# A change to a kernel

A Trainium2 kernel in raw Bass. Each change is traced through the code before it is run; then its result is given, and at the end why.

## The inputs

From the reference program:

~~~python
D_MODEL = 2048
BATCH = 1
SEQ = 2048
DEPTH = 1
CHUNK = 64
MEM_TOKENS = 256
MIX_WIDTH = D_MODEL
A_HEAD_DIM = 64
A_WIDTH = MIX_WIDTH // 2
A_HEADS = A_WIDTH // A_HEAD_DIM
A_KV_HEADS = max(1, A_HEADS // 8)
A_GROUP = A_HEADS // A_KV_HEADS
A_KV_WIDTH = A_KV_HEADS * A_HEAD_DIM
WINDOW = 128
WINDOW_CHUNKS = WINDOW // CHUNK
A_KEYS = WINDOW_CHUNKS * CHUNK
CONV_WIDTH = MIX_WIDTH // 4
CONV_TAPS = 3
MEM_HEADS = 4
MEM_WIDTH = MIX_WIDTH - A_WIDTH - CONV_WIDTH
MEM_HEAD_DIM = MEM_WIDTH // MEM_HEADS
N_BUCKETS = 32
MAX_DISTANCE = WINDOW
EPS = 1e-6
SPLIT_SIZES = (A_WIDTH, A_KV_WIDTH, A_KV_WIDTH, A_WIDTH,
               CONV_WIDTH, CONV_WIDTH, CONV_WIDTH, CONV_WIDTH,
               MEM_WIDTH, MEM_WIDTH)
IN_WIDTH = sum(SPLIT_SIZES)
kernel_name = "hymba_style_swa_sink_shortconv_memxattn_layer"
_drawn_inputs = setup_inputs
def setup_inputs(seed: int = 0) -> dict:
    key = jax.random.key(seed)
    ks = jax.random.split(key, 16)
    f32 = jnp.float32
    x = jax.random.normal(ks[0], (BATCH, SEQ, D_MODEL), f32)
    mem = jax.random.normal(ks[1], (BATCH, MEM_TOKENS, D_MODEL), f32)
    ln_gain = 1.0 + 0.02 * jax.random.normal(ks[2], (DEPTH, D_MODEL), f32)
    w_in = jax.random.normal(ks[3], (DEPTH, D_MODEL, IN_WIDTH), f32) * D_MODEL ** -0.5
    q_norm_a = 1.0 + 0.02 * jax.random.normal(ks[4], (DEPTH, A_HEAD_DIM), f32)
    k_norm_a = 1.0 + 0.02 * jax.random.normal(ks[5], (DEPTH, A_HEAD_DIM), f32)
    sinks = 0.5 * jax.random.normal(ks[6], (DEPTH, A_HEADS), f32)
    conv_w = jax.random.normal(ks[7], (DEPTH, CONV_TAPS, CONV_WIDTH), f32) * CONV_TAPS ** -0.5
    mem_ln_gain = 1.0 + 0.02 * jax.random.normal(ks[8], (DEPTH, D_MODEL), f32)
    w_mem_kv = jax.random.normal(ks[9], (DEPTH, D_MODEL, 2 * MEM_WIDTH), f32) * D_MODEL ** -0.5
    q_norm_m = 1.0 + 0.02 * jax.random.normal(ks[10], (DEPTH, MEM_HEAD_DIM), f32)
    k_norm_m = 1.0 + 0.02 * jax.random.normal(ks[11], (DEPTH, MEM_HEAD_DIM), f32)
    w_out = jax.random.normal(ks[12], (DEPTH, MIX_WIDTH, D_MODEL), f32) * MIX_WIDTH ** -0.5
    rel_bias = 0.5 * jax.random.normal(ks[13], (N_BUCKETS, A_HEADS), f32)
    return {"x": x, "mem": mem, "ln_gain": ln_gain, "w_in": w_in,
            "q_norm_a": q_norm_a, "k_norm_a": k_norm_a, "sinks": sinks, "conv_w": conv_w,
            "mem_ln_gain": mem_ln_gain, "w_mem_kv": w_mem_kv, "q_norm_m": q_norm_m,
            "k_norm_m": k_norm_m, "w_out": w_out, "rel_bias": rel_bias}
def setup_inputs(seed=0):
    import zlib
    import numpy as np
    out = dict(_drawn_inputs(seed))
    spreads = {}
    factors = {'ln_gain': 4.698,
     'q_norm_a': 57.51,
     'k_norm_a': 49.679,
     'sinks': 8.0,
     'mem_ln_gain': 41.3,
     'q_norm_m': 40.006,
     'k_norm_m': 40.375,
     'rel_bias': 8.0}
    for name, (base, spread) in spreads.items():
        noise = np.random.default_rng([zlib.crc32(name.encode()), seed]).standard_normal(out[name].shape)
        drawn = base * np.exp(spread * noise) if base else spread * noise
        out[name] = __import__('jax').numpy.asarray(drawn.astype(out[name].dtype))
    for name, factor in factors.items():
        out[name] = (out[name] * factor).astype(out[name].dtype)
    return out
~~~

## The kernel

This version passes the check below. Parts that the changes do not touch are left out, as marked.

~~~python
import itertools
import math
from contextlib import ExitStack
import numpy as np
import concourse.bass as bass
from concourse import mybir
F32 = mybir.dt.float32
F32R = mybir.dt.float32r
ALU = mybir.AluOpType
ACT = mybir.ActivationFunctionType
AX = mybir.AxisListType
P = 128
# ... lines 13 to 25 left out
TT = TOK // P
# ... lines 27 to 66 left out
CONV_FIRST_AT = 44
EDGES_AT = 8
CONV_UNIT = {45: 0, 47: 1}
CONV_AT = {49: (2, 3)}
LAST_SLOT = {}
_s = 0
for _j, _b in enumerate(BLOCKS):
    _s += KV_SLOTS if _b == "KV" else SB_SLOTS
    LAST_SLOT[_s - 1] = (_j, _b)
FIRST_TURNS = [[]] * 7 + [[0], [1, 2], [3, 4], [5, 6], [7, 8], [9], [10, 11], [12, 13], [14, 15]]
K_TURN_MEM = 12
FIRST_SQUARE_AT = (0, 2, 3, 4, 1, 5)
MEM_SQUARED = 5
FIRST_X_LOAD_AT = {0: 1, 1: 2, 2: 3}
BIAS_OUT_AT = 5
BIAS_IN_AT = 11
BIAS_LOADS = 8
VECS_AT = 1
MEM_PARTS = ((0, 4), (4, 8), (8, 16))
MEM_HIGH_AT = {1: (4, 5), 2: (6,), 3: (7,)}
FIRST_SCALE_AT = {3: (1,), 4: (2, 3)}
MEM_TURN_AT = {0: (2, 3), 1: (4, 5), 3: (6, 7)}
UNIT_TURNS = (3, 7)
ACT_QUADS = (0, 2, 3)
HIGH_QUADS = len(ACT_QUADS)
DVE_LOWS = (0, 3, 4, 5, 6, 7, 8)
LAST_RSQRT = 2 + TT
BIAS_AT = 3
MEM_GAIN, GAIN, TAPS, NORMS, VECS = 0, KT, 2 * KT, 2 * KT + 12, 2 * KT + 16
REL = KEYS + CHUNK - 1
ROW = REL + 1
PRODUCTS = (("A11", "B11"), ("S2", "T2"), ("A12", "B21"), ("S3", "T3"), ("S1", "T1"), ("A22", "T4"),
            ("S4", "B22"))
T_ROW = {"T1": 0, "T3": 1, "T4": 2, "T2": 3}
OPENS = (0, 1, 4)
HALF_K = KT // 2
PRODUCT_SLOTS = 4
PAIR_SLOTS = len(PRODUCTS) * PRODUCT_SLOTS
PAIRS = 8
GATE_COLUMNS = ((G_A, G_A + 512), (G_C, G_M))
OUT_SLOTS = PAIRS * PAIR_SLOTS
COMBINE_AT = {8: 1, 13: 2, 20: 4, 0: 6}
# ... lines 109 to 116 stand in the diff
X_LOAD_AT = {1: 0, 4: 1, 7: 2, 10: 3}
X_SQUARE_AT = {3: 0, 6: 1, 9: 2, 12: 3}
X_RSQRT_AT = {4: 0, 7: 1, 10: 2}
X_RSQRT_LATE_AT = {13: 3}
X_SCALE_AT = {5: 0, 8: 1, 10: 2, 14: 3}
X_FLIP_AT = {5: 0, 8: 1, 10: 2, 14: 3}
X_GAIN_AT = {6: 0, 9: 1, 13: 2, 15: 3}
H_STORE_AT = {7: 0, 10: 1, 15: 2, 16: 3}
H_LOAD_AT = {23: 1, 35: 0, 49: 3}
H_LOAD_POS = {1: 2}
H_SPLIT_AT = {47: (0, 1), 48: (2, 3, 4), 49: (5, 6, 7), 50: (8, 9), 51: (10, 11)}
H_SPLIT_NEXT = {0: (12, 13), 1: (14, 15)}
TOP_LOAD_AT = {35: 0}
TOP_LOAD_LATE = {2: 2, 3: 3}
LAST_LOAD_POS = {51: ("low", 0), 53: ("top", 1), 55: ("low", 2), 57: ("low", 1), 58: ("low", 3)}
HALF_LOAD_AT = {(0, 6): 0, (0, 12): 5, (0, 15): 4, (0, 18): 1, (0, 22): 2, (0, 26): 7, (1, 2): 6,
                (1, 6): 3}
X_HALF_LOAD_AT = {(2, 4): 0, (2, 6): 1, (2, 8): 2, (2, 23): 3, (3, 4): 4, (3, 6): 5, (3, 8): 6,
                  (3, 23): 7}
T_LOAD_AT = {7: 0, 11: 1, 18: 2, 24: 3, 29: 4, 33: 5, 38: 6, 43: 7}
T_SUM_AT = {8: (0, 0), 9: (0, 2), 15: (1, 0), 16: (1, 2), 19: (2, 0), 22: (2, 2), 25: (3, 0), 26: (3, 2),
            30: (4, 0), 31: (4, 2), 34: (5, 0), 35: (5, 2), 39: (6, 0), 40: (6, 2), 44: (7, 0),
            45: (7, 2)}
T_STORE_AT = {10: 0, 17: 1, 23: 2, 28: 3, 32: 4, 36: 5, 41: 6, 47: 7}
ROWS_STORE_AT = {36: 0}
ROWS_STORE_NEXT = {1: (1, 3, 2)}
ROWS_STORE_LATE = {4: 1, 5: 3, 6: 2}
def bucket_one_hot():
    rel = np.arange(REL) - (KEYS - 1)
    half, exact = BUCKETS // 2, BUCKETS // 4
    n = np.abs(rel)
    nf = np.maximum(n, 1).astype(np.float32)
    large = exact + (np.log(nf / np.float32(exact)) / np.float32(math.log(MAX_DISTANCE / exact))
                     * np.float32(half - exact)).astype(np.int32)
    bucket = np.where(rel > 0, half, 0) + np.where(n < exact, n, np.minimum(large, half - 1))
    return (np.arange(BUCKETS)[:, None] == bucket[None, :]).astype(np.float32)
def program(nc, x, mem, ln_gain, w_in, q_norm_a, k_norm_a, sinks, conv_w, mem_ln_gain, w_mem_kv,
            q_norm_m, k_norm_m, w_out, rel_bias, one_hot, gain_rows, bias_rows, q_rows,
            h_rows, half_rows, w_sums, out):
    x, mem, out = x[0], mem[0], out[0]
    w_in, w_mem_kv, w_out = w_in[0], w_mem_kv[0], w_out[0]
    ctx = ExitStack()
    with ctx:
# ... lines 160 to 163 left out
        def sem(name):
            return ctx.enter_context(nc.semaphore(name))
# ... lines 166 to 185 left out
        stage = sb("stage", [P, TT, 512])
# ... lines 187 to 195 left out
        p1 = xt[:, :].rearrange("p (t c) -> p t c", t=TT)
        u2 = nc.alloc_sbuf_tensor_at("u2", [P, TT, 512], F32, offset=vals_at)
        u3 = nc.alloc_sbuf_tensor_at("u3", [P, TT, 512], F32, offset=u3_at)
# ... lines 199 to 291 left out
        k_normed = sem("k_normed")
        k_turned = sem("k_turned")
        k_ready = sem("k_ready")
        mem_ready = sem("mem_ready")
        unmasked = sem("unmasked")
        q_squared = sem("q_squared")
        q_summed = sem("q_summed")
        q_meaned = sem("q_meaned")
        q_rstd = sem("q_rstd")
        scored = sem("scored")
        biased = sem("biased")
        masked = sem("masked")
        maxed = sem("maxed")
        shifted = sem("shifted")
        sink_ready = sem("sink_ready")
        exped = sem("exped")
        denom_ready = sem("denom_ready")
        inverted = sem("inverted")
        probs_ready = sem("probs_ready")
        turned = sem("turned")
        moved = [sem(f"moved{i}") for i in range(2)]
        probs_t_ready = sem("probs_t_ready")
        valued = sem("valued")
        o_ready = sem("o_ready")
        conv_first = sem("conv_first")
        conv_step = sem("conv_step")
        edge_step = sem("edge_step")
        silu_ready = sem("silu_ready")
        mixed = sem("mixed")
        rows_stored = sem("rows_stored")
        half_in = [sem(f"half_in{n}") for n in range(8)]
        x_gained = sem("x_gained")
        h_stored = sem("h_stored")
        h_in = [sem(f"h_in{n}") for n in range(4)]
        top_in = [sem(f"top_in{n}") for n in range(4)]
        low_in = [sem(f"low_in{n}") for n in range(4)]
        t_in = sem("t_in")
        t_step = sem("t_step")
        t_stored = sem("t_stored")
        s2_step = sem("s2_step")
        s_made = sem("s_made")
        a_hi_ready = sem("a_hi_ready")
        a_lo_ready = sem("a_lo_ready")
# ... lines 335 to 340 stand in the diff
        OUT_DONE = GROUPS * 3 * USES + MEM_DONE
        def lows_of(count):
            return 2 * count - sum(1 for n in DVE_LOWS if n < count)
        def first_low_stands(eng, count):
            eng.wait_ge(lo_ready, lows_of(count) + 1)
        def second_low_stands(eng, count):
            if count in DVE_LOWS:
                eng.wait_ge(dve_low, DVE_LOWS.index(count) + 1)
            else:
                eng.wait_ge(lo_ready, lows_of(count) + 2)
        def product_stands(eng, r, i, t):
            n = r * len(PRODUCTS) + i
            if t < 3:
                eng.wait_ge(dense_done, OUT_DONE + 3 * n + t + 1)
            else:
                eng.wait_ge(half_used, 2 * (OUT_BASE + PRODUCT_SLOTS * (n + 1)))
        def product_banks(r, i):
            one, other = (ps_s, ps_t, ps_z, ps_o), acc
            first = (one, other) if r % 2 == 0 else (other, one)
            return first[i % 2]
        def gating(r):
            return r % 4 < 2
        def nth_pair(r):
            return 2 * (r // 4) + r % 2
        def x_row(rows, k):
            return rows.rearrange("p (x k a) -> p k x a", k=4, a=32)[:, k % 4]
        def tiles4(buf, kq):
            return buf[:, 4 * kq:4 * kq + 4, :].rearrange("p b t -> p (b t)")
        def a_tile(r, which, k):
            if gating(r):
                return x_row(tiles4(x_top if which == "top" else x_low, k // 4), k)
            return (half_top if which == "top" else half_low)[:, k, :].rearrange(
                "p (x a) -> p x a", a=32)
        def in_32s(tile):
            return tile.rearrange("p (x a) -> p x a", a=32)
        def a_source(j, h):
            r, i, s = j // PAIR_SLOTS, j % PAIR_SLOTS // PRODUCT_SLOTS, j % PRODUCT_SLOTS
            k, name = 2 * k_order(r, i)[s] + h, PRODUCTS[i][0]
            if name in ("S3", "S1", "S4"):
                return in_32s(s_sum[:, h, :])
            which, at = {"A11": ("top", k), "A12": ("top", HALF_K + k), "S2": ("low", k),
                         "A22": ("low", HALF_K + k)}[name]
            return a_tile(r, which, at)
# ... lines 384 to 390 left out
        def buffer_free(eng, r, block):
            if r == 0:
                return
            if gating(r - 1):
                eng.wait_ge(mixed, 16 * nth_pair(r - 1) + MIXED_COUNT[block] + 4)
            else:
                eng.wait_ge(stored[block], 16 * nth_pair(r - 1) + 16)
        def reads_of(r):
            return sum(READS_A_PAIR - 4 * gating(n) for n in range(r))
        def reads_in(r, i):
            return 4 * (i - (gating(r) and i > 2))
        def gated_rows(r, block):
            top = block[1] == "1"
            quarter = 2 * (r % 2) + (block[2] == "2")
# ... lines 405 to 410 left out
        def out_block(r, token_half, column_half):
            row, col = (r // 4) * 1024 + 512 * token_half, (r % 2) * 1024 + 512 * column_half
            return slice(row, row + 512), slice(col, col + 512)
# ... lines 414 to 422 left out
        def q_blocks(kind):
            return slice(12, 16) if kind == 2 else slice(4 * kind, 4 * kind + 4)
# ... lines 425 to 428 left out
        def a_query(a, c, p):
            rows = slice(64 * (p // 2), 64 * (p // 2) + 64)
# ... lines 431 to 434 left out
        def h_fetch(eng, group, kq, to, landed):
            eng.dma_start(to.rearrange("p (x y) -> p x y", y=4 * 32),
                          h_rows[group, :, :, P * kq:P * kq + P].rearrange("x p y -> p x y")
                          ).then_inc(landed, 16)
        def regions_scored(eng, g, kq):
            if kq == 0:
                eng.wait_ge(scored, g * UNITS + 8)
            elif kq == 1:
                eng.wait_ge(scored, g * UNITS + LAST_LOCAL + 1)
            elif kq == 2:
# ... lines 445 to 471 left out
        def first_rows(tile):
            if tile < 2:
                return (xt if tile == 0 else stage[:, :, :].rearrange("p a b -> p (a b)"))[:, :] \
# ... lines 475 to 477 left out
        def mem_load(eng, part, tile):
            first, end = MEM_PARTS[part]
            eng.dma_start(first_rows(tile)[:, first:end, :], rows_in(mem, tile)[:, first:end, :]
                          ).then_inc(mem_in[2 * part + tile], 16)
        @block.sync
        def _(sp):
            def weights(slot_mod, count, first, src):
                if not first:
# ... lines 486 to 597 left out
        @block.gpsimd
        def _(pool):
# ... lines 600 to 617 left out
            def query_root(g, kind, part):
                cols = slice(16 * part, 16 * part + 16)
# ... lines 620 to 625 left out
            def t_sum(g, n, first):
                done = 4 * (SB_SLOTS * g + n)
                b11, b12, b21, b22 = (stage[:, c, :] for c in range(4))
                if first == 0:
                    pool.wait_ge(t_in, 32 * (SB_SLOTS * g + n + 1))
                    nc.gpsimd.tensor_tensor(b11, b12, b11, ALU.subtract).then_inc(t_step, 1)
                    nc.gpsimd.tensor_tensor(b12, b22, b12, ALU.subtract).then_inc(t_step, 1)
                else:
                    pool.wait_ge(t_step, done + 2)
                    nc.gpsimd.tensor_tensor(b22, b22, b11, ALU.subtract).then_inc(t_step, 1)
                    pool.wait_ge(t_step, done + 3)
                    nc.gpsimd.tensor_tensor(b21, b21, b22, ALU.subtract).then_inc(t_step, 1)
            def first_root(at):
                tile = FIRST_SQUARE_AT[at]
                rsqrt((mem_scale if tile < 2 else x_scale)[:, tile:tile + 1], x_mean[:, tile:tile + 1], 1,
                      x_meaned, at + 1, x_rstd)
            def x_item(tile):
                rsqrt(x_scale[:, 0:1], x_mean[:, 0:1], 1, x_meaned, tile + 1, x_rstd)
            low(0, 0)
            low(1, 1)
            for s in range(MEM_SLOTS):
                if s == LAST_RSQRT:
                    first_root(s - 1)
                low((s + 2) % 4, s + 2)
                if 0 < s < LAST_RSQRT:
                    first_root(s - 1)
                if s == SB_SLOTS:
                    rsqrt(k_scale[:, :], k_mean[:, :], 8, k_meaned, 1, k_rstd)
            for g in range(GROUPS):
                base = g * GROUP_SLOTS + MEM_SLOTS
                for s in range(GROUP_SLOTS):
                    if s in X_RSQRT_AT:
                        x_item(2 + TT + g * TT + X_RSQRT_AT[s])
                    low((s + 2) % 4, base + s + 2)
                    if g:
                        for k in H_SPLIT_NEXT.get(s, ()):
                            h_low(g - 1, k)
                    if s in X_RSQRT_LATE_AT:
                        x_item(2 + TT + g * TT + X_RSQRT_LATE_AT[s])
                    if g < GROUPS - 1:
                        for k in H_SPLIT_AT.get(s, ()):
                            h_low(g, k)
                    if s == KV_SLOTS:
                        rsqrt(k_scale[:, :], k_mean[:, :], 8, k_meaned, g + 2, k_rstd)
                    for kind, part in RSQRT_AT.get(s, ()):
# ... lines 671 to 681 stand in the diff
                if first == 0:
                    pool.wait_ge(half_in[quarter + 4 * (block[1] == "2")], 16 * (r // 4) + 16)
                for t in range(first, end):
                    pool.wait_ge(silu_ready, 16 * nth_pair(r) + MIXED_COUNT[block] + t + 1)
                    to = rows[:, 4 * quarter + t, :]
                    nc.gpsimd.tensor_tensor(to, gates[:, t, :], to, ALU.mult).then_inc(mixed, 1)
            for j in range(OUT_SLOTS):
                if j + 2 < OUT_SLOTS:
                    low((j + 2) % 4, OUT_BASE + j + 2)
                r, at = j // PAIR_SLOTS, j % PAIR_SLOTS
                if gating(r):
# ... lines 693 to 707 stand in the diff
                mem_load(act, 0, tile)
            for s in (exped, probs_t_ready, o_ready):
                act.sem_inc(s, 1)
            for b in (2, 3):
                act.sem_inc(bank_free[b], MEM_USES)
            def high(slot_mod, count, early_slot=False):
                act.wait_ge(raw_in[slot_mod], (count - slot_mod) * 4 + 16)
                for half in range(2):
                    if not early_slot:
                        act.wait_ge(half_used, 2 * (count - 2) + half + 1)
                    nc.scalar.activation(w_hi[:, 2 * (slot_mod % 2) + half, :],
                                         raw[:, slot_mod, HALF * half:HALF * half + HALF],
                                         ACT.Copy).then_inc(hi_ready, 1)
            def x_load(g, n):
                act.wait_ge(x_flipped, g * TT + max(n - 1, 0) + 1)
                if g == n == 0:
                    act.wait_ge(k_meaned, 1)
                if g and n == 0:
                    act.wait_ge(x_free, 8 + g * KT + 8)
                if n == 1:
                    act.wait_ge(rows_stored, 64 * g)
                row = (g + 1) % GROUPS * TOK + n * P
                act.dma_start(x_bufs[n % 2], x[row:row + P, :]).then_inc(x_in, 16)
            def first_x_load(tile):
                act.dma_start(first_rows(2 + tile), rows_in(x, tile)).then_inc(first_in[tile], 16)
            def first_square(at):
                tile = FIRST_SQUARE_AT[at]
                if tile < 2:
                    for part in range(len(MEM_PARTS)):
                        act.wait_ge(mem_in[2 * part + tile], 16)
                else:
                    act.wait_ge(first_in[tile - 2], 16)
                act.wait_ge(x_squares, at)
                nc.scalar.activation(squares[:, :].rearrange("p (k c) -> p k c", c=P),
                                     first_rows(tile), ACT.Square,
                                     accum_out=x_sq[:, tile:tile + 1]).then_inc(x_squares, 1)
            def x_square(g, n):
                act.wait_ge(x_in, 16 * (TT * g + n) + 16)
                act.wait_ge(x_meaned, 2 + TT + g * TT + n)
                if g:
                    act.wait_ge(x_free, 8 + g * KT + 12)
                nc.scalar.activation(x_scratch, x_bufs[n % 2], ACT.Square,
# ... lines 750 to 803 left out
            def t_load(g, n):
                act.wait_ge(k_turned, g + 3)
                act.wait_ge(t_stored, 16 * (SB_SLOTS * g + n))
                for half in range(2):
# ... lines 808 to 811 left out
                    act.dma_start(stage[:, :, :].rearrange("p (h n) c -> p h n c", h=2)[:, :, half, :],
                                  src[:, col:col + 512].rearrange(
                                      "(h k p) c -> k p h c", h=2, p=P)[n]).then_inc(t_in, 16)
            def t_store(g, n):
                act.wait_ge(t_step, 4 * (SB_SLOTS * g + n + 1))
                act.dma_start(w_sums[g, :, P * n:P * n + P, :].rearrange("s p c -> p s c"),
                              stage[:, :, :]).then_inc(t_stored, 16)
            def values_kv(g, slots):
# ... lines 820 to 824 left out
                for t in range(TT):
                    sums_stand(act, g * DONE + MEM_DONE, t, slots)
                    nc.scalar.activation(stage[:, 2:4, t * P:t * P + P],
# ... lines 828 to 831 left out
                nc.scalar.activation(
                    vals[:, :, :, :, :].rearrange("p (t w) a b c -> p w t a b c", w=2)[:, 1, :, :, 0, :],
                    stage[:, 3, :].rearrange("p (t a c) -> p t a c", t=TT, a=A_KV),
                    ACT.Copy).then_inc(v_hi, 1)
            def evacuate(j, name, g, slots):
# ... lines 837 to 839 left out
                elif name in TOKEN_BLOCKS:
# ... lines 841 to 847 left out
                elif name == "C":
# ... lines 849 to 892 left out
            def attention_out(g, u):
# ... lines 894 to 896 left out
                if kind == "M":
                    to = ungated[:, 12 + 2 * c:14 + 2 * c, :].rearrange(
                        "p b (t i q) -> p b t i q", t=TT, i=4)[:, :, :, a, :]
                    nc.scalar.activation(to, ps_o[:, 0:256].rearrange("p (h t q) -> p h t q", h=2, t=TT),
# ... lines 901 to 918 left out
            for s in range(MEM_SLOTS):
                if s == SB_SLOTS - 1:
                    act.wait_ge(x_rstd, MEM_SQUARED)
                    for m in range(2):
                        act.wait_ge(half_used, 2 * SB_SLOTS) if m else act.wait_ge(dense_done, 1)
                        nc.scalar.activation(stage[:, 2 + m, :], acc[m][:, :], ACT.Copy,
# ... lines 925 to 947 left out
            def a_high(j, h):
# ... lines 949 to 953 left out
                elif name == "S2":
                    act.wait_ge(s2_step, 16 * (r // 2) + 4 * s + h + 3)
                elif gating(r):
# ... lines 957 to 960 left out
                elif name == "A11":
                    act.wait_ge(mixed, 32 * (r // 4) + 16)
                elif name == "A12" and kq == 0:
# ... lines 964 to 1021 left out
            def gate_silu(r, block):
                gp = nth_pair(r)
                if block == "c11":
                    if r == 0:
                        act.wait_ge(half_used, 2 * (OUT_BASE + 2))
                    else:
                        act.wait_ge(mixed, 16 * (gp - 1) + 4)
                        act.wait_ge(resid_added, 12 * 2 * (r // 4))
                for t in range(TT):
                    if block == "c11":
                        product_stands(act, r, 2, t)
                        nc.scalar.activation(stage[:, t, :], product_banks(r, 2)[t][:, :],
                                             ACT.Silu).then_inc(silu_ready, 1)
                    else:
                        i = {"c22": 4, "c21": 5, "c12": 6}[block]
                        act.wait_ge(sums_read, reads_of(r) + reads_in(r, i) - 4 + t + 1)
                        to = {"c22": u3, "c21": p1, "c12": u2}[block][:, t, :]
                        nc.scalar.activation(to, to, ACT.Silu).then_inc(silu_ready, 1)
            def rows_of(dram, r, token_half, column_half):
                rows, cols = out_block(r, token_half, column_half)
                return dram[rows, cols].rearrange("(t p) c -> p t c", p=P)
            for j in range(OUT_SLOTS):
                r, at = j // PAIR_SLOTS, j % PAIR_SLOTS
                n = nth_pair(r)
                if at == 1 and r and not gating(r - 1):
                    act.wait_ge(sums_read, reads_of(r))
                    act.dma_start(rows_of(out, r - 1, 0, 1), u2[:, :, :]).then_inc(stored["c12"], 16)
                if at == LAST_SILU_AT and r and gating(r - 1):
                    gate_silu(r - 1, "c12")
                if at == PRODUCT_SLOTS:
                    buffer_free(act, r, "c21")
                    for t in range(TT):
                        product_stands(act, r, 0, t)
                        nc.scalar.activation(p1[:, t, :], product_banks(r, 0)[t][:, :],
                                             ACT.Copy).then_inc(p1_kept, 1)
                if gating(r) and at in SILU_AT:
                    gate_silu(r, SILU_AT[at])
                if j + 2 < OUT_SLOTS:
                    high((j + 2) % 4, OUT_BASE + j + 2)
                    for h in range(2):
                        a_high(j + 2, h)
                if r == 0:
                    if at in ROWS_STORE_LATE:
                        rows_store(GROUPS - 1, ROWS_STORE_LATE[at])
                    if at in TOP_LOAD_LATE:
                        top_load(act, TOP_LOAD_LATE[at])
                if (r % 4, at) in HALF_LOAD_AT:
                    half_load(r, HALF_LOAD_AT[r % 4, at])
                if (r, at) in X_HALF_LOAD_AT:
                    x_half_load(X_HALF_LOAD_AT[r, at])
                if gating(r):
                    continue
# ... lines 1074 to 1082 stand in the diff
                    act.dma_start(rows_of(out, r, 0, 0), stage[:, :, :]).then_inc(stored["c11"], 16)
# ... lines 1084 to 1092 stand in the diff
                if at == 27:
                    act.wait_ge(sums_read, reads_of(r) + 20)
                    act.dma_start(rows_of(out, r, 1, 0), p1[:, :, :]).then_inc(stored["c21"], 16)
            for t in range(TT):
                act.wait_ge(sums_read, reads_of(PAIRS) - TT + t + 1)
                rows, cols = out_block(PAIRS - 1, 0, 1)
                act.dma_start(out[rows, cols].rearrange("(t p) c -> t p c", p=P)[t], u2[:, t, :]
                              ).then_inc(stored["c12"], 16)
            for c in ("c11", "c21", "c22"):
                act.wait_ge(stored[c], 16 * PAIRS // 2)
            act.wait_ge(stored["c12"], 16 * (PAIRS // 2 - 1 + TT))
        @block.vector
        def _(dve):
            dve.sem_inc(x_flipped, 1)
            nc.vector.memset(keys[:, :, :], 0.0).then_inc(c_dve, 1)
            nc.vector.memset(v_carry[:, :], 0.0).then_inc(c_dve, 1)
            nc.vector.memset(carry[:, :, :], 0.0).then_inc(c_dve, 1)
            nc.vector.memset(prev_mask[:, :], MASKED).then_inc(unmasked, 1)
            dve.wait_ge(c_dve, 3)
            def first_mean(at):
                tile = FIRST_SQUARE_AT[at]
                dve.wait_ge(x_squares, at + 1)
                nc.vector.tensor_scalar(x_mean[:, tile:tile + 1], x_sq[:, tile:tile + 1], 1.0 / D, EPS,
                                        ALU.mult, ALU.add).then_inc(x_meaned, 1)
            def first_scale(at):
                tile = FIRST_SQUARE_AT[at]
                dve.wait_ge(x_rstd, at + 1)
                rows = first_rows(tile)
                nc.vector.tensor_scalar(rows, rows, x_scale[:, tile:tile + 1], None,
                                        ALU.mult).then_inc(x_scaled, 1)
            def first_low(k):
                dve.wait_ge(x_hi, HIGH_QUADS + k + 1)
                nc.vector.scalar_tensor_tensor(
                    out=h_lo[:, k, :], in0=turn_banks[k % 2][:, :], scalar=gain[:, k:k + 1],
                    in1=h_hi[:, k, :].bitcast(F32), op0=ALU.mult,
                    op1=ALU.subtract).then_inc(x_free, 1)
            def mem_low(quad):
                tile, q = quad % 2, quad // 2
                if quad in ACT_QUADS:
                    dve.wait_ge(x_hi, ACT_QUADS.index(quad) + 1)
                else:
                    dve.wait_ge(mem_hi, sum(1 for n in range(quad + 1) if n not in ACT_QUADS))
                for j in range(4):
# ... lines 1136 to 1155 left out
            def x_mean_of(g, n):
                dve.wait_ge(x_squares, 2 + TT + g * TT + n + 1)
                nc.vector.tensor_scalar(x_mean[:, 0:1], x_sq[:, 0:1], 1.0 / D, EPS,
                                        ALU.mult, ALU.add).then_inc(x_meaned, 1)
# ... lines 1160 to 1177 left out
            def key_means(rows, sq, width, count, raw_wait, low_between=()):
# ... lines 1179 to 1183 left out
                nc.vector.tensor_reduce(k_sq[:, :], sq.rearrange("p (h d) -> p h d", d=width), AX.X,
                                        ALU.add).then_inc(k_summed, 1)
                dve.wait_ge(k_summed, count)
                nc.vector.tensor_scalar(k_mean[:, :], k_sq[:, :], 1.0 / width, EPS,
                                        ALU.mult, ALU.add).then_inc(k_meaned, 1)
# ... lines 1189 to 1205 left out
            def values_low(g, slots):
                v = vals[:, :, :, :, :].rearrange("p w a b c -> p w (a b c)").bitcast(F32)
                w = vals[:, :, :, :, :].rearrange("p w a b c -> p w (a b c)")
                for t in range(TT):
                    dve.wait_ge(kv_copied, TT * g + t + 1)
                    to = stage[:, 2:4, t * P:t * P + P]
                    nc.vector.tensor_tensor(to, acc[t][:, 0:256].rearrange("p (a c) -> p a c", a=2), to,
                                            ALU.add).then_inc(bank_free[t], 1)
                dve.wait_ge(v_hi, g + 1)
                odd = vals[:, :, :, :, :].rearrange("p (t w) a b c -> p w t a b c", w=2)[:, 1]
                nc.vector.tensor_tensor(odd[:, :, :, 1, :],
                                        stage[:, 3, :].rearrange("p (t a c) -> p t a c", t=TT, a=A_KV),
# ... lines 1218 to 1226 left out
            def query_means(g, kind):
                n = QCOLS[kind]
                dve.wait_ge(q_squared, g * 3 + kind + 1)
                nc.vector.tensor_reduce(
                    q_sq[:, 0:n], ungated[:, q_blocks(kind), :].rearrange(
                        "p t (h d) -> p (t h) d", h=n // 4), AX.X, ALU.add).then_inc(q_summed, 1)
                dve.wait_ge(q_summed, g * 3 + kind + 1)
                nc.vector.tensor_scalar(q_mean[:, 0:n], q_sq[:, 0:n], n / 4 / 512, EPS,
                                        ALU.mult, ALU.add).then_inc(q_meaned, 1)
            def scale_queries(g, kind, part):
                n = QCOLS[kind]
                dve.wait_ge(q_rstd, g * 5 + Q_PARTS_DONE[kind] - Q_PARTS[kind] + part + 1)
                t = slice(TT // Q_PARTS[kind] * part, TT // Q_PARTS[kind] * (part + 1))
# ... lines 1240 to 1243 left out
            def turn_queries(g, kind, first, end):
                parts = Q_PARTS_DONE[kind] - Q_PARTS[kind] + (end - 1) // (TT // Q_PARTS[kind]) + 1
                dve.wait_ge(q_normed, g * 5 + parts)
                for t in range(first, end):
                    rows = early[:, q_blocks(kind), :][:, t, :].rearrange("p (h c j) -> p j h c", h=4, j=4)
                    if kind == 2:
                        to = flat(ungated, kind).rearrange("p (j h t a) -> p j h t a", j=4, h=4, t=TT)[
                            :, :, :, t, :]
                    else:
                        to = flat(ungated, kind).rearrange("p (j t h a) -> p j t h a", j=4, h=4, t=TT)[
                            :, :, t, :, :]
                    last = nc.vector.transpose(to, rows)
# ... lines 1256 to 1262 left out
            def attention_sum(g, u):
# ... lines 1264 to 1266 left out
                for h in range(2):
                    o = ungated[64 * h:64 * h + 64, 4 * a:4 * a + 4, CHUNK * c:CHUNK * c + CHUNK
                                ].rearrange("p b (e q) -> p b e q", e=2)
                    last = nc.vector.tensor_tensor(o, hi[:, h], o, ALU.add)
# ... lines 1271 to 1278 left out
            def softmax(g, u):
# ... lines 1280 to 1291 left out
                else:
# ... lines 1293 to 1297 left out
                    for half in range(2):
                        last = nc.vector.tensor_tensor(
                            pb[:, 256 * half:256 * half + 256], pair_bank(2 * half)[:, 0:256],
                            bias[:, 4 * a + 2 * half:4 * a + 2 * half + 2, :].rearrange(
                                "p b k -> p (b k)"), ALU.add)
                    last.then_inc(biased, 1)
                    dve.wait_ge(biased, A + 1)
                    if c == 0:
                        dve.wait_ge(unmasked, min(g, 1) + 1)
                        prev = pb.rearrange("p (b k) -> p b k", b=4)[:, :, 0:CHUNK]
                        nc.vector.tensor_scalar(prev, prev, prev_mask[:, 0:1], None,
                                                ALU.add).then_inc(masked, 1)
# ... lines 1310 to 1316 left out
                    nc.vector.tensor_tensor(sink_in[:, :], sink_p[:, 4 * a:4 * a + 4], shift[:, :],
                                            ALU.add).then_inc(sink_ready, 1)
                    beside_exp(g, UNIT_SLOTS[u])
                    dve.wait_ge(exped, U + 2)
                    nc.vector.tensor_tensor(denom[:, :], total[:, :], sink_exp,
                                            ALU.add).then_inc(denom_ready, 1)
# ... lines 1323 to 1336 left out
            def conv_block(g, b):
# ... lines 1338 to 1343 left out
                link(nc.vector.scalar_tensor_tensor(
                    out=y[:, 1:], in0=u[:, 0:TOK - 1], scalar=taps[:, 1, b:b + 1], in1=y[:, 1:],
                    op0=ALU.mult, op1=ALU.add), 1)
                link(nc.vector.scalar_tensor_tensor(
                    out=y[:, 2:], in0=u[:, 0:TOK - 2], scalar=taps[:, 0, b:b + 1], in1=y[:, 2:],
                    op0=ALU.mult, op1=ALU.add), 2)
            def edge_products(g):
# ... lines 1351 to 1358 left out
                nc.vector.tensor_tensor(edge[:, :, 0], edge[:, :, 0], edge_of[:, :],
                                        ALU.add).then_inc(edge_step, 1)
            def conv_edges(g):
# ... lines 1362 to 1364 left out
                nc.vector.tensor_tensor(y, y, edge[:, :, :], ALU.add).then_inc(conv_step, 1)
                nc.vector.tensor_copy(carry[:, :, :], early[:, 8:12, TOK - 2:TOK]).then_inc(conv_step, 1)
                dve.wait_ge(conv_step, g * CONV_STEPS + 2)
            def evacuate(j, name, g, slots):
# ... lines 1369 to 1371 left out
                elif name == "X":
# ... lines 1373 to 1379 left out
                elif name == "B":
# ... lines 1381 to 1415 left out
            mem_keys = stage[:, 2:4, :].rearrange("p m c -> p (m c)")
# ... lines 1417 to 1436 left out
            def a_sum(j, h):
# ... lines 1438 to 1442 left out
                elif name == "S1":
                    ins = (a_tile(r, "top", k), s2, ALU.add)
                elif name == "S4":
# ... lines 1446 to 1454 left out
                nc.vector.tensor_tensor(in_32s(s_sum[:, h, :]), *ins).then_inc(s_made, 1)
            def a_low(j, h):
                dve.wait_ge(a_hi_ready, 2 * j + h + 1)
                hi, lo = a_parts(j, h)
                nc.vector.tensor_tensor(in_32s(lo), a_source(j, h), in_32s(hi.bitcast(F32)),
                                        ALU.subtract).then_inc(a_lo_ready, 1)
            def s2_tiles(r, n):
                k0 = 2 * k_order(r, 1)[n]
                if gating(r):
                    for kq in (k0 // 4, 2 + k0 // 4):
                        dve.wait_ge(low_in[kq], 16 * (r // 4) + 16)
                    dve.wait_ge(top_in[k0 // 4], 16 * (r // 4) + 16)
                else:
                    dve.wait_ge(mixed, 32 * (r // 4) + (24 if k0 >= 4 else 28))
                for k in (k0, k0 + 1):
                    low = a_tile(r, "low", k)
                    nc.vector.tensor_tensor(low, low, a_tile(r, "top", k),
                                            ALU.subtract).then_inc(s2_step, 1)
                for k in (k0, k0 + 1):
                    low = a_tile(r, "low", k)
                    dve.wait_ge(s2_step, 16 * (r // 2) + 4 * n + (k - k0) + 1)
                    nc.vector.tensor_tensor(low, low, a_tile(r, "low", HALF_K + k),
                                            ALU.add).then_inc(s2_step, 1)
            def last_mix(r, block, first, end):
                quarter, rows = gated_rows(r, block)
                gates = {"c21": p1, "c12": u2}[block]
                if first == 0:
                    dve.wait_ge(half_in[quarter + 4 * (block[1] == "2")], 16 * (r // 4) + 16)
                dve.wait_ge(mixed, 16 * nth_pair(r) + MIXED_COUNT[block] + first)
                for t in range(first, end):
                    dve.wait_ge(silu_ready, 16 * nth_pair(r) + MIXED_COUNT[block] + t + 1)
                    to = rows[:, 4 * quarter + t, :]
                    nc.vector.tensor_tensor(to, gates[:, t, :], to, ALU.mult).then_inc(mixed, 1)
            def combine(r, i):
                out_to, addend = {1: (u2, p1), 2: (stage, stage), 3: (u3, p1), 4: (u3, u3), 5: (p1, p1),
                                  6: (u2, u2)}[i]
                if i == 1:
                    dve.wait_ge(p1_kept, 4 * r + 4)
                    buffer_free(dve, r, "c12")
                elif i == 3:
                    buffer_free(dve, r, "c22")
                elif i == 4 and gating(r):
# ... lines 1497 to 1506 stand in the diff
                    nc.vector.tensor_tensor(out_to[:, t, :], product_banks(r, i)[t][:, :],
                                            addend[:, t, :], ALU.add).then_inc(sums_read, 1)
            for g in range(GROUPS):
                base = g * GROUP_SLOTS + MEM_SLOTS
                last = g == GROUPS - 1
                for s in range(GROUP_SLOTS):
                    if last and s >= GROUP_SLOTS - 2:
                        for h in range(2):
                            a_low(s - GROUP_SLOTS + 2, h)
                    if s in LAST_SLOT:
                        evacuate(*LAST_SLOT[s], g, base + s + 1)
                    if s == KV_SLOTS:
                        def kv_raw():
                            for t in range(TT):
                                dve.wait_ge(bank_free[t], g * USES + MEM_USES + 1)
                        key_means(stage[:, 2, :], stage[:, 1, :], A_HEAD, g + 2, kv_raw)
                        key_scale(stage[:, 2, :], 8, A_HEAD, g + 2)
                    if s == K_TURN_SLOT:
                        keys_in(g)
                    if s == EDGES_AT:
                        edge_products(g)
                    if s in VALUES_AT and UNIT[VALUES_AT[s]][0] == "A":
                        attention_sum(g, VALUES_AT[s])
                    if s in SPLIT_AT and s not in SCORES_AT:
                        probs_low(g, SPLIT_AT[s])
                    if s in SCORES_AT:
                        softmax(g, SCORES_AT[s])
                        turn_probs(g, SCORES_AT[s])
                    if s in MEAN_AT:
                        query_means(g, MEAN_AT[s])
                    for kind, part in SCALE_AT.get(s, ()):
                        scale_queries(g, kind, part)
                    if s in Q_TURN_AT:
                        turn_queries(g, *Q_TURN_AT[s])
                    if s in X_FLIP_AT:
                        x_flip(g, X_FLIP_AT[s])
                    if s in X_GAIN_AT:
                        x_gain(g, X_GAIN_AT[s])
                    if s == CONV_FIRST_AT:
                        conv_edges(g)
                    for b in CONV_AT.get(s, ()):
                        conv_block(g, b)
# ... lines 1549 to 1570 left out
        @block.tensor
        def _(pe):
# ... lines 1573 to 1578 left out
            def split_product(dst, st, mv, first, last):
                nc.tensor.matmul(dst, st[0], mv[0], start=first, stop=False)
# ... lines 1581 to 1604 left out
            def token_slot(s, slots, par, count, uses, hi, lo, tiles, tiles_low=None):
# ... lines 1606 to 1612 left out
                for h, kk, t in in_order(inner, tiles, edge_slot):
# ... lines 1614 to 1624 left out
                    if s == slots - 1 and h == 1 and kk == inner - 1 and t < tiles - 1:
                        last.then_inc(dense_done, 1)
                    if t == tiles - 1 and kk == inner - 1:
                        last.then_inc(half_used, 1)
            def key_value_slot(s, par, count, uses):
# ... lines 1630 to 1634 left out
                for h, kk, t in in_order(2, TT, edge_slot):
# ... lines 1636 to 1639 left out
                    k, cols = 4 * s + 2 * h + kk, slice(width * kk, width * kk + width)
                    tokens = slice(P * t, P * t + P)
# ... lines 1642 to 1651 left out
            def product_slot(j):
# ... lines 1653 to 1656 left out
                for h in range(2):
# ... lines 1658 to 1660 left out
                    for t in range(TT):
                        if s == h == 0:
                            before_product(r, i, t)
                        cols = slice(P * t, P * t + P)
                        at = 2 * par + h
                        first = s == h == 0 and i in OPENS
# ... lines 1667 to 1671 left out
                        nc.tensor.matmul(banks[t][:, :], st[0], mv[0],
                                         start=first, stop=False, skip_group_check=True)
# ... lines 1674 to 1682 left out
            def before_product(r, i, t):
                if i == 2:
                    pe.wait_ge(p1_kept, 4 * r + t + 1)
                elif i > 2:
                    if i == 4 and gating(r):
                        pe.wait_ge(silu_ready, 16 * nth_pair(r) + t + 1)
                    else:
                        pe.wait_ge(sums_read, reads_of(r) + (reads_in(r, i - 2) - 4) + t + 1)
                elif r:
                    pe.wait_ge(sums_read, reads_of(r - 1) + reads_in(r - 1, 5 + i) - 4 + t + 1)
                elif i == 0:
# ... lines 1694 to 1715 left out
            def scores(g, u):
# ... lines 1717 to 1725 left out
                if kind == "M":
# ... lines 1727 to 1729 left out
                    elif g:
# ... lines 1731 to 1735 left out
                else:
                    if LOCAL[u]:
                        pe.wait_ge(probs_ready, g * UNITS + LOCAL.index(LOCAL[u] - 1) + 1)
                    elif g:
                        pe.wait_ge(probs_ready, (g - 1) * UNITS + LAST_LOCAL + 1)
                    for p in PAIR_ORDER:
                        rows = slice(64 * (p // 2), 64 * (p // 2) + 64)
# ... lines 1743 to 1771 left out
            def turn_keys(g):
# ... lines 1773 to 1776 left out
                for t in range(TT):
                    last = nc.tensor.transpose(ps_t[:, P * t:P * t + P],
                                               stage[:, 2, P * t:P * t + P], ident[:, :])
# ... lines 1780 to 1787 left out
            for s in range(MEM_SLOTS):
# ... lines 1789 to 1806 left out
                if s == K_TURN_MEM:
                    pe.wait_ge(k_normed, 1)
                    pe.wait_ge(bias_sb, 1)
                    for half in range(2):
                        for h in range(M_HEADS):
                            last = nc.tensor.transpose(
                                (ps_o if half == 0 else ps_z)[:, P * h:P * h + P],
                                stage[:, 2 + half, P * h:P * h + P], ident[:, :])
                        last.then_inc(k_turned, 1)
            for g in range(GROUPS):
                base = g * GROUP_SLOTS + MEM_SLOTS
                at = 0
                for j, name in enumerate(BLOCKS):
                    uses = g * USES + MEM_USES + j
                    for s in range(KV_SLOTS if name == "KV" else SB_SLOTS):
# ... lines 1822 to 1825 left out
                        elif name in TOKEN_BLOCKS:
# ... lines 1827 to 1870 left out
~~~

## The check

Each version is built for the chip and then run in the instruction-level simulator with its race detector on. The run must end, and the outputs must be finite and agree with the reference within bounds. A version can fail by a data race, a semaphore race, a deadlock, NaN or inf, wrong values, a read of memory that it has not written, or a refusal by the build. The simulator fills memory that was never written with NaN and refuses most reads of bytes that still belong to an earlier tile. The race detector takes semaphore waits and drains, with what follows from them, as order. Queue order serves between TensorE's matmuls and transposes, except in the row-tile case below; on another engine it does not order a compute instruction's write after an earlier compute instruction's read, whatever the distance. It also counts as data races, when nothing orders them, two engines on one PSUM bank and 32-partition quadrant, reads included; two matmuls from different row tiles of one tiling mode into one bank and quadrant; and two Pool instructions in which different Q7 cores both read or both write the same 16 partitions, the cores being counted from each operand's start partition. A wait on an engine's compute instruction covers its earlier compute instructions. Most reads of SBUF or PSUM bytes last written under another tensor's name are refused, padding included.

## Change 1, to the kernel above

~~~diff
--- before.py
+++ after.py
@@ -109,8 +109,11 @@
 COMBINE_LATE_AT = {17: 3, 25: 5}
 READS_A_PAIR = 4 * (len(PRODUCTS) - 1)
 SILU_AT = {12: "c11", 21: "c22", 26: "c21"}
-MIX_AT = {13: ("c11", 0, 2), 14: ("c11", 2, 4), 21: ("c22", 0, 3), 22: ("c22", 3, 4),
+MIX_AT = {18: ("c11", 0, 2), 19: ("c11", 2, 4), 21: ("c22", 0, 2), 26: ("c22", 2, 4),
           27: ("c21", 0, 2)}
+RESID_AT = {18: ("c22", 0, 8), 19: ("c22", 2, 8), 20: ("c21", 0, 12), 21: ("c21", 2, 12),
+            26: ("c12", 0, 4), 27: ("c12", 2, 4)}
+STAGE_LOADS = 3
 LAST_SILU_AT = 1
 LAST_MIX_AT = {0: ("c21", 2, 4), 6: ("c12", 0, 2), 7: ("c12", 2, 4)}
 MIXED_COUNT = {"c11": 0, "c22": 4, "c21": 8, "c12": 12}
@@ -335,6 +338,7 @@
         p1_kept = sem("p1_kept")
         sums_read = sem("sums_read")
         stage_in = sem("stage_in")
+        stage_half_in = [sem(f"stage_half_in{n}") for n in range(2)]
         resid_added = sem("resid_added")
         stored = {c: sem(f"stored_{c}") for c in ("c11", "c12", "c21", "c22")}
         block = ctx.enter_context(nc.Block())
@@ -671,11 +675,16 @@
                         query_root(g, kind, part)
                     if s in T_SUM_AT:
                         t_sum(g, *T_SUM_AT[s])
-            def add_resid(r, to, t, made, loaded):
-                pool.wait_ge(sums_read, reads_of(r) + made)
-                pool.wait_ge(stage_in, 64 * nth_pair(r) + loaded)
-                nc.gpsimd.tensor_tensor(to[:, t, :], to[:, t, :], stage[:, t, :],
-                                        ALU.add).then_inc(resid_added, 1)
+            def add_resid(r, block, first, made):
+                to = {"c22": u3, "c21": p1, "c12": u2}[block]
+                if block == "c21":
+                    pool.wait_ge(stage_half_in[first // 2], 16 * nth_pair(r) + 16)
+                else:
+                    pool.wait_ge(stage_in, 16 * (STAGE_LOADS * nth_pair(r) + (2 if block == "c22" else 3)))
+                for t in (first, first + 1):
+                    pool.wait_ge(sums_read, reads_of(r) + made + (t + 1 if block == "c22" else 0))
+                    nc.gpsimd.tensor_tensor(to[:, t, :], to[:, t, :], stage[:, t, :],
+                                            ALU.add).then_inc(resid_added, 1)
             def mix(r, block, first, end):
                 quarter, rows = gated_rows(r, block)
                 gates = {"c11": stage, "c22": u3, "c21": p1, "c12": u2}[block]
@@ -693,15 +702,8 @@
                     if at in MIX_AT:
                         mix(r, *MIX_AT[at])
                     continue
-                if at in (9, 10):
-                    for t in (2 * (at - 9), 2 * (at - 9) + 1):
-                        add_resid(r, u2, t, t + 1, 16)
-                if at in (18, 19):
-                    for t in (2 * (at - 18), 2 * (at - 18) + 1):
-                        add_resid(r, u3, t, 8 + t + 1, 48)
-                if at in (21, 22):
-                    for t in (2 * (at - 21), 2 * (at - 21) + 1):
-                        add_resid(r, p1, t, 12, 64)
+                if at in RESID_AT:
+                    add_resid(r, *RESID_AT[at])
         @block.scalar
         def _(act):
             for tile in range(2):
@@ -1074,9 +1076,6 @@
                 if at == 2:
                     act.wait_ge(mixed, 32 * (r // 4) + 20)
                     act.wait_ge(resid_added, 12 * n)
-                    act.dma_start(stage[:, :, :], rows_of(x, r, 0, 1)).then_inc(stage_in, 16)
-                if at == 11:
-                    act.wait_ge(resid_added, 12 * n + 4)
                     act.dma_start(stage[:, :, :], rows_of(x, r, 0, 0)).then_inc(stage_in, 16)
                 if at == 14:
                     act.wait_ge(sums_read, reads_of(r) + 8)
@@ -1084,9 +1083,14 @@
                 if at == 16:
                     act.wait_ge(stored["c11"], 16 * n + 16)
                     act.dma_start(stage[:, :, :], rows_of(x, r, 1, 1)).then_inc(stage_in, 16)
-                if at == 20:
+                if at in (19, 20):
+                    tiles = slice(2 * (at - 19), 2 * (at - 19) + 2)
+                    act.wait_ge(resid_added, 12 * n + 2 * (at - 19) + 2)
+                    act.dma_start(stage[:, tiles, :], rows_of(x, r, 1, 0)[:, tiles, :]
+                                  ).then_inc(stage_half_in[at - 19], 16)
+                if at == 23:
                     act.wait_ge(resid_added, 12 * n + 8)
-                    act.dma_start(stage[:, :, :], rows_of(x, r, 1, 0)).then_inc(stage_in, 16)
+                    act.dma_start(stage[:, :, :], rows_of(x, r, 0, 1)).then_inc(stage_in, 16)
                 if at == 21:
                     act.wait_ge(sums_read, reads_of(r) + 16)
                     act.dma_start(rows_of(out, r, 1, 1), u3[:, :, :]).then_inc(stored["c22"], 16)
@@ -1497,10 +1501,12 @@
                     dve.wait_ge(sums_read, reads_of(r) + reads_in(r, 3))
                 elif not gating(r):
                     if i == 2:
-                        dve.wait_ge(stage_in, 64 * nth_pair(r) + 32)
+                        dve.wait_ge(stage_in, 16 * (STAGE_LOADS * nth_pair(r) + 1))
                     elif i == 4:
+                        dve.wait_ge(resid_added, 12 * nth_pair(r) + 4)
+                    elif i == 5:
                         dve.wait_ge(resid_added, 12 * nth_pair(r) + 8)
-                    elif i == 5:
+                    elif i == 6:
                         dve.wait_ge(resid_added, 12 * nth_pair(r) + 12)
                 for t in range(TT):
                     product_stands(dve, r, i, t)
~~~

### Trace

1. The hunks in order.
 - Constants: `MIX_AT` moves the Pool gating multiplies of c11 to slots 18 and 19 and splits c22 over 21 and 26. `RESID_AT` and `STAGE_LOADS = 3` are new.
 - Semaphores: two `stage_half_in` are added.
 - Pool `add_resid`: now per block, two tiles a call, on u3, p1 or u2 with `stage`.
 - Pool loop: the three fixed-slot branches become `if at in RESID_AT`.
 - Scalar loop: slot 2 loads rows (0,0), the slot 11 load goes, slots 19 and 20 load halves of (1,0), slot 23 loads (0,1).
 - Vector `combine`: the waits of products 2, 4, 5 and 6 are rewritten.

2. Block names against rows. c11 is stored to (0,0), c22 to (1,1), c21 to (1,0), c12 to (0,1). Load 1 is (0,0), added in `combine` 2 through `2: (stage, stage)`. Load 2, `rows_of(x, r, 1, 1)`, feeds c22/u3. The halves, `rows_of(x, r, 1, 0)`, feed c21/p1. Load 3, (0,1), feeds c12/u2. Each residual meets its own block once. The half destination `stage[:, tiles, :]` and its source slice are both [128, 2, 512], SBUF from DRAM on the Scalar queue.

3. Count of `stage_in`: three a pair. For r=2, n=0: `combine` 2 waits 16, c22 waits 32, c12 waits 48. For r=3, n=1: 64, 80, 96. For r=7, n=3: 160, 176, 192. Can two of these loads be in flight together, so that partial increments mix, against which the DMA page of the Trainium skill warns? Load 2 waits `stored["c11"]`, whose store waits `sums_read` +8, which follows the Vector wait for load 1. Load 3 waits `resid_added` 12n+8, after both Pool waits for load 2. The next load 1 waits 12(n+1), after both Pool waits for load 3. One is in flight at a time, so neither a partial fill nor an unordered increment arises. Each `stage_half_in` gets one increment a pair and is waited at 16n+16; its next increment needs the later pair's adds.

4. Count of `resid_added`, Pool order 18, 19, 20, 21, 26, 27: +2, +4 (u3), +6, +8 (p1), +10, +12 (u2). Twelve a pair, as `12 * 2 * (r // 4)` in `gate_silu` needs: 24 at r=4, with r=2 and r=3 done.

5. Overwrites of `stage`. Does the half load at slot 19 cover tiles that Pool still reads? It writes tiles 0,1 and waits 12n+2, the u3 adds of tiles 0,1. At slot 20 tiles 2,3 wait 12n+4. Load 3 overwrites all at 12n+8, after p1 tiles 0 to 3. Load 1 of the next nongating pair waits 12n with its own n, thus the previous u2 adds. At r=6 it also waits `mixed` 52, the c11 multiply of pair r=5. Load 2 follows the finished c11 store. All are ordered.

6. Reads of the sums. Nongating `sums_read` runs 1 to 4 for product 1, 5 to 8 for 2, 9 to 12 for 3, 13 to 16 for 4, 17 to 20 for 5, 21 to 24 for 6. The u3 add waits 8+t+1, after `combine` 3 wrote that tile. The p1 add waits 12, after `combine` 3 read all of p1. The u2 add waits 4, after `combine` 1 wrote it. `combine` 4 modifies u3 after 12n+4, 5 modifies p1 after 12n+8, 6 modifies u2 after 12n+12. The removed u2 add at slots 9 and 10 was needed before `combine` 6; that wait is now explicit.

7. Does `combine`'s elif chain drop a wait? Product 1 and product 3 take the buffer branches; 4 for a nongating pair falls past `i == 4 and gating(r)` into `elif not gating(r)`. The stores use sums 8, 16, 20 and the full pair, each after the residual.

8. Deadlock, nongating pair. Pool at 18 runs `low` for 20, then needs load 2 (Scalar slot 16) and sums 9,10 (`combine` 3 at 17, product slots 12 to 15). Scalar at 19 has already issued `high` for 21, which waits for slot 19; then it waits Pool's first add. Slot 19 needs work prepared at 17 on each engine, before these waits. Pool at 20 runs `low` for 22, then needs the half load of Scalar 19. Scalar at 20 needs Pool 19. Pool at 21 needs Scalar 20.
 Vector at 20 waits Pool 19 for 12n+4. Tensor slot 20 needs sums 9 to 12, already there; slot 24 needs `combine` 4. Vector at 25 waits Pool 21. Scalar at 23 waits Pool 21, Pool at 26 and 27 wait Scalar 23. Vector's `combine` 6, at slot 0 of the next pair, waits Pool 27. Pool 27 first runs `low` for the next pair's slot 1, which needs slot 27; its banks wait for `combine` 4, and its operands are prepared at 25, behind Scalar's wait at 23 for Pool 21. Each edge goes to an earlier slot or to an engine already past it; no cycle closes.

9. Last pair, r=7: `j + 2 < OUT_SLOTS` fails at 26 and 27, but `if at in RESID_AT` stands outside it, so the adds run and reach 48. The final `combine` 6 call lies in left-out lines and its wait is 12·3+12 = 48, which matches.

10. Gating pairs. The order of `mixed` stays c11, c22, c21, c12: 2+2 at 18 and 19, 2 at 21, 2 at 26, 2 at 27, the rest by `last_mix`. c11's `stage` is held until slot 19; the next writer is `gate_silu` at slot 12 of the next pair, waiting `mixed` 16·(gp−1)+4, or load 1 waiting 32·(r//4)+20. u3 is held until 26; the next writer is `combine` 3 at slot 17 of the next pair, behind `buffer_free` at count 8. In r=0 the half rows are loaded at slots 6, 12 and 15, before 18, 21 and 27. For r=1 they come at (0,22), (0,26), (1,2).

11. Could a reader of the gated rows now wait in a circle? `s2_tiles` of r=2 waits `mixed` 24, completed by Pool at slot 26 of r=1, formerly 22. Its call slots are left out. The same function also waits 28, which needs Vector's `last_mix` at slot 0 of r=2, and its consumer `a_high` for S2 first comes at slot 2 of r=2. Calls at slot 24 of r=1 or later meet Pool's slot 26 without a cycle, if nothing that Pool's slot 26 depends on stands behind the call on Vector; an earlier call would trouble. No printed line shows one.

12. Legality: Pool operands are all SBUF float tiles over the full 128 partitions, so each core keeps its own partitions. No PSUM access moves engine. Two semaphores are added and the full list is partly left out.

13. Weighing: no fault is met in the printed lines. The riskiest new access is the half load of `stage` at slot 19 while u3 adds still read tiles 2,3; it is closed by the disjoint `tiles` slice and `act.wait_ge(resid_added, 12 * n + 2 * (at - 19) + 2)`. What remains open is the unseen slot of `s2_tiles`. The forecast is a pass.

Verdict before the run: it passes the check (chance of passing: 87 in 100).

### Result

The version passed the check. It also gave the right result on a Trainium2 chip.

## Why change 1 passed

A near version failed with a semaphore race:

~~~text
SemaphoreRace: Pool (I-3760) waits for semaphore $225 stage_in >= 48, which can be met by Activation (I-8567) (incremented it to 48) and also by Activation (I-8580) (incremented it to 64): on hardware the wait may pass after either.
~~~

From that version to this one:

~~~diff
--- before.py
+++ after.py
@@ -112,7 +112,7 @@
 MIX_AT = {18: ("c11", 0, 2), 19: ("c11", 2, 4), 21: ("c22", 0, 2), 26: ("c22", 2, 4),
           27: ("c21", 0, 2)}
-RESID_AT = {18: ("c22", 0, 8, 2), 19: ("c22", 2, 8, 2), 20: ("c21", 0, 12, 3), 21: ("c21", 2, 12, 4),
-            26: ("c12", 0, 4, 5), 27: ("c12", 2, 4, 5)}
-RESID_LOADS = 5
+RESID_AT = {18: ("c22", 0, 8), 19: ("c22", 2, 8), 20: ("c21", 0, 12), 21: ("c21", 2, 12),
+            26: ("c12", 0, 4), 27: ("c12", 2, 4)}
+STAGE_LOADS = 3
 LAST_SILU_AT = 1
 LAST_MIX_AT = {0: ("c21", 2, 4), 6: ("c12", 0, 2), 7: ("c12", 2, 4)}
@@ -339,4 +339,5 @@
         sums_read = sem("sums_read")
         stage_in = sem("stage_in")
+        stage_half_in = [sem(f"stage_half_in{n}") for n in range(2)]
         resid_added = sem("resid_added")
         stored = {c: sem(f"stored_{c}") for c in ("c11", "c12", "c21", "c22")}
@@ -675,7 +676,10 @@
                     if s in T_SUM_AT:
                         t_sum(g, *T_SUM_AT[s])
-            def add_resid(r, block, first, made, loads):
+            def add_resid(r, block, first, made):
                 to = {"c22": u3, "c21": p1, "c12": u2}[block]
-                pool.wait_ge(stage_in, 16 * (RESID_LOADS * nth_pair(r) + loads))
+                if block == "c21":
+                    pool.wait_ge(stage_half_in[first // 2], 16 * nth_pair(r) + 16)
+                else:
+                    pool.wait_ge(stage_in, 16 * (STAGE_LOADS * nth_pair(r) + (2 if block == "c22" else 3)))
                 for t in (first, first + 1):
                     pool.wait_ge(sums_read, reads_of(r) + made + (t + 1 if block == "c22" else 0))
@@ -1084,5 +1088,5 @@
                     act.wait_ge(resid_added, 12 * n + 2 * (at - 19) + 2)
                     act.dma_start(stage[:, tiles, :], rows_of(x, r, 1, 0)[:, tiles, :]
-                                  ).then_inc(stage_in, 16)
+                                  ).then_inc(stage_half_in[at - 19], 16)
                 if at == 23:
                     act.wait_ge(resid_added, 12 * n + 8)
@@ -1498,5 +1502,5 @@
                 elif not gating(r):
                     if i == 2:
-                        dve.wait_ge(stage_in, 16 * (RESID_LOADS * nth_pair(r) + 1))
+                        dve.wait_ge(stage_in, 16 * (STAGE_LOADS * nth_pair(r) + 1))
                     elif i == 4:
                         dve.wait_ge(resid_added, 12 * nth_pair(r) + 4)
~~~

The tightest place is the pair of half loads of `stage` at Activation slots 19 and 20. The second waits `12 * n + 2 * (at - 19) + 2`, which is 12n+4. That is met by Pool's u3 adds at slot 19, not by the p1 adds at slot 20. So both halves can be in flight before Pool waits for the first.

Each half now has its own count: `).then_inc(stage_half_in[at - 19], 16)`, met by `pool.wait_ge(stage_half_in[first // 2], 16 * nth_pair(r) + 16)`. Each semaphore gets one increment a pair, and the next pair's follows that pair's adds.

The near version put both halves on `stage_in`. For r=2, n=0, its first p1 wait was 16·(5·0+3)=48. The message reports I-8567 raising the count to 48 and I-8580 to 64, either able to meet that wait; at five loads a pair these are the third and fourth, the two half loads.

The message supplies the checker's rule. The Trainium skill's DMA page gives the chip's side: engines of two DMAs finish independently, so a shared count can be filled by the later one before the earlier has landed, and it asks for one semaphore per in-flight slot. The near version on a chip is not run.

The other three loads stay on `stage_in` because each is issued only after the previous count was waited for.

The trace in hindsight. The forecast was right. Step 3 decided it: it asked whether loads sharing a count can overlap, found the three `stage_in` loads in sequence, and found one increment a pair on each `stage_half_in`. It did not say that the two halves overlap each other, which is why they need separate semaphores.



Step 11 rested on left-out lines: "Calls at slot 24 of r=1 or later meet Pool's slot 26 without a cycle" was a guess, since neither the call slot of `s2_tiles` nor Pool's `low` is printed. The pass settles that doubt for the simulated program. Steps 8, 9 and 12 also leaned on unprinted `low`, the final `combine` call and the full semaphore list; the finished runs settle those.

To carry over. When one DMA load is split into pieces issued on separate conditions, check whether the second's increment is ordered after the wait for the first or after the first's increment; if it is ordered after neither, and the pieces are waited for one by one, each piece needs its own semaphore, or the second needs such an order.
